# A change to a kernel

A Trainium2 kernel in Tile. Each change is traced through the code before it is run; then its result is given, and at the end why.

## The inputs

From the reference program:

~~~python
D_MODEL = 1024
BATCH = 1
SEQ = 512
DEPTH = 2
GRID_W = 64
CTX_LEN = 256
HEAD_DIM = 64
NA_HEADS = 8
NA_WIN_ROWS = 8
NA_WIN_COLS = 16
GQA_Q_HEADS = 8
GQA_KV_HEADS = 2
Q_BLOCK = 128
ROPE_THETA = 10000.0
ROPE_AXIS_DIM = HEAD_DIM // 2
NA_DIM = NA_HEADS * HEAD_DIM
GQA_Q_DIM = GQA_Q_HEADS * HEAD_DIM
GQA_KV_DIM = GQA_KV_HEADS * HEAD_DIM
ATT_SPLITS = (NA_DIM, 2 * NA_DIM, 3 * NA_DIM, 3 * NA_DIM + GQA_Q_DIM, 3 * NA_DIM + GQA_Q_DIM + GQA_KV_DIM)
ATT_IN = 3 * NA_DIM + GQA_Q_DIM + 2 * GQA_KV_DIM
RWKV_HEADS = 8
RWKV_HEAD = 64
RWKV_DIM = RWKV_HEADS * RWKV_HEAD
DECAY_LORA = 32
ICLR_LORA = 32
GATE_LORA = 96
RWKV_GN_EPS = 64e-5
RWKV_IN = 4 * RWKV_DIM
MLSTM_HEADS = 4
MLSTM_HEAD = 128
MLSTM_DIM = MLSTM_HEADS * MLSTM_HEAD
MLSTM_CHUNK = 64
MLSTM_IN = 4 * MLSTM_DIM + 4 * MLSTM_HEADS
REC_IN = RWKV_IN + MLSTM_IN
D_MIX = NA_DIM + GQA_Q_DIM
N_EXPERTS = 64
TOP_K = 6
EXPERT_FF = 256
SHARED_FF = 256
ROUTED_SCALE = 2.5
MOE_BLOCK = 128
N_REC_LAYERS = DEPTH // 2
~~~

The reference program's inputs, by name, type and shape:

~~~text
x: float32 [1, 512, 1024]
c: float32 [1, 1024]
ctx: float32 [1, 256, 1024]
c_ctx: float32 [1024]
ada_w: float32 [2, 1024, 6144]
ada_b: float32 [2, 6144]
ln_g: float32 [2, 2, 1024]
ln_b: float32 [2, 2, 1024]
mix_w_out: float32 [2, 1024, 1024]
att_w_in: float32 [1, 1024, 2304]
na_rpb: float32 [1, 8, 15, 31]
qk_gain: float32 [1, 2, 64]
rec_w_in: float32 [1, 1024, 4112]
rwkv_mu: float32 [1, 6, 512]
rwkv_w0: float32 [1, 2, 512]
rwkv_w1: float32 [1, 2, 512, 32]
rwkv_w2: float32 [1, 2, 32, 512]
rwkv_a0: float32 [1, 2, 512]
rwkv_a1: float32 [1, 2, 512, 32]
rwkv_a2: float32 [1, 2, 32, 512]
rwkv_g1: float32 [1, 512, 96]
rwkv_g2: float32 [1, 96, 512]
rwkv_kvec: float32 [1, 2, 512]
rwkv_rk: float32 [1, 8, 64]
rwkv_gn: float32 [1, 2, 512]
mlstm_gate_b: float32 [1, 4, 4]
mlstm_norm: float32 [1, 512]
moe_router: float32 [2, 1024, 64]
moe_bias: float32 [2, 64]
moe_w1: float32 [2, 64, 1024, 256]
moe_w3: float32 [2, 64, 1024, 256]
moe_w2: float32 [2, 64, 256, 1024]
shared_w1: float32 [2, 1024, 256]
shared_w3: float32 [2, 1024, 256]
shared_w2: float32 [2, 256, 1024]
~~~

## The kernel

This version passes the check below. Parts that the changes do not touch are left out, as marked.

~~~python
import functools
import itertools
import math
from contextlib import contextmanager
from contextlib import ExitStack
import numpy as np
import concourse.bass as bass
import concourse.tile as tile
from concourse import mybir
F32 = mybir.dt.float32
F32R = mybir.dt.float32r
BF16 = mybir.dt.bfloat16
I32 = mybir.dt.int32
AF = mybir.ActivationFunctionType
OP = mybir.AluOpType
AX = mybir.AxisListType
ENGINE = mybir.EngineType
PSUM = bass.MemoryType.PSUM
DRAM = bass.MemoryType.DRAM
D = 1024
KT = 8
NLAT = 512
# ... lines 23 to 56 left out
    off, parts, at = {}, [], 0
# ... lines 58 to 71 left out
    both = np.stack([c2, s2]).reshape(2, 4, 128, 64).transpose(2, 0, 1, 3)
# ... lines 73 to 75 left out
    row, col = t // 64, t % 64
# ... lines 77 to 94 left out
    both = [np.concatenate([strict[d], incl[d]], 1) for d in range(2)]
# ... lines 96 to 99 left out
    off, parts, at = {}, [], 0
# ... lines 101 to 110 left out
FIRST = 2
# ... lines 112 to 116 left out
def units_of(caps):
# ... lines 118 to 130 left out
    first, chains = [u for c in chains[:FIRST] for u in c], chains[FIRST:]
# ... lines 132 to 134 left out
        two = some[2].pop()
# ... lines 136 to 154 left out
EVEN_ODD = [0, 2, 4, 6, 1, 3, 5, 7]
def rec_layouts(g, a):
# ... lines 157 to 161 left out
        at = (0, 64, 32, 96)[n]
# ... lines 163 to 177 left out
    heads = lambda v: v.reshape(v.shape[:-1] + (8, 64))[..., EVEN_ODD, :].reshape(v.shape)
# ... lines 179 to 231 left out
    at = [[0, n, late[0] if late else 0.0, g] for g, n, *late in parts]
# ... lines 233 to 259 left out
    def tile(self, shape, dtype, name, tag=None, bufs=1):
        if name in self.pools:
            return self.pools[name](shape, dtype)
        n, tag = math.prod(shape[1:]), tag or name
        at = tag, self.count.get(tag, 0) % bufs
        self.count[tag] = self.count.get(tag, 0) + 1
        if at not in self.made:
            self.take(at, n)
        v = self.made[at][:shape[0], :n]
        if len(shape) > 2:
            v = v.rearrange("p (a b) -> p a b" if len(shape) == 3 else "p (a b c) -> p a b c",
                            **dict(zip("abc", shape[1:])))
        return v
class Kern:
    def __init__(self, tc, ins, out, es):
# ... lines 275 to 277 left out
        self.ps = es.enter_context(tc.tile_pool(name="ps", bufs=1, space=PSUM))
        self.dr = es.enter_context(tc.tile_pool(name="dr", bufs=1, space=DRAM))
# ... lines 280 to 283 left out
        for k, (at, n) in off.items():
# ... lines 285 to 291 left out
    def bank(self, shape=(128, 512), dtype=F32):
        return self.ps.tile(list(shape), dtype, name="pb", tag="pb", bufs=4)
    def pair(self, shape=(128, 1024), dtype=F32):
        return self.ps.tile(list(shape), dtype, name="pp", tag="pp", bufs=2)
    def copy(self, out, in_):
        self.flip ^= 1
        if self.flip:
            self.nc.scalar.copy(out, in_)
        else:
            self.nc.vector.tensor_copy(out, in_)
    last = None
    def crit(self, *a, **k):
        self.last = self.nc.tensor.matmul(*a, **k)
    def crit_t(self, *a, **k):
        self.last = self.nc.tensor.transpose(*a, **k)
# ... lines 307 to 330 left out
    def ada(self, layer, ns, pool, bufs):
        nc = self.nc
        p = self.bank((128, 256))
        for i, n in enumerate(ns):
            w = pool.tile([128, KT, 256], F32, name="ada_w", tag="ada_w", bufs=bufs)
            nc.sync.dma_start(w, self.i["ada_w"][layer, n])
            for a in range(2):
                for g in range(4):
                    nc.tensor.matmul(p[32 * g:32 * g + 32], self.cz[:, 4 * a + g, 30 - 2 * i:62 - 2 * i],
                                     w[:, 4 * a + g, :], start=i + a == 0, stop=i + 1 == len(ns) and a == 1,
                                     tile_position=(0, 32 * g), skip_group_check=True)
# ... lines 342 to 350 left out
        at = slice(ns[0], ns[-1] + 1, ns[1] - ns[0])
# ... lines 352 to 355 left out
        one = [i for i, n in enumerate(ns) if n // 4 in (1, 4)]
# ... lines 357 to 374 left out
        at = {n: v[:, k] for k, n in enumerate(names)}
# ... lines 376 to 393 left out
    def row(self, pool, layer, name, out=None):
# ... lines 395 to 398 left out
    def attention(self, mT):
# ... lines 400 to 403 left out
        hp = es.enter_context(tc.tile_pool(name="hT", bufs=1))
        h_hi = hp.tile([128, KT, NTOK], F32R, name="h_hi")
        h_lo = hp.tile([128, KT, NTOK], F32R, name="h_lo")
        wp = es.enter_context(tc.tile_pool(name="attw", bufs=1, reuse_waits="tile"))
# ... lines 408 to 422 left out
        ps = [self.bank((128, 256)) for t in range(2)]
        ps += [p[:, s] for p in (self.pair(), self.pair()) for s in (slice(0, 256), slice(512, 768))]
        with tc.tile_pool(name="ada", bufs=1, reuse_waits="tile") as adp:
# ... lines 426 to 518 left out
        bp = tc.alloc_tile_pool(name="gqa", bufs=1, reuse_waits="tile")
# ... lines 520 to 592 left out
            allsums[g] = ap.tile([128, 6, 2], F32, name="sums", tag="sums", bufs=3)
        def first(g, b, s):
# ... lines 595 to 600 left out
            S = self.pair((128, n))
# ... lines 602 to 609 left out
            P = Ps[g, b, s] = bp.tile([128, NTOK], F32, name="P", tag="P", bufs=4)
# ... lines 611 to 661 left out
        def vtiles(b):
            if b > 3:
                return [va[:, 4], va[:, 5]]
            lat = {0: [va[:, 0], va[:, 1]], 1: [vs[:, 0], vs[:, 1]], 2: [vs[:, 1], vs[:, 2]],
# ... lines 666 to 668 left out
        def na_first(g, b):
# ... lines 670 to 678 left out
            S = self.pair((128, 2, 512))
            P = Ps[g, b] = [np_.tile([128, 512], F32, name="P", tag="P", bufs=4) for s in range(2)]
# ... lines 681 to 722 left out
        nc.scalar.activation(few, sums, AF.Identity, scale=-1.0 / D, accum_out=v[:, 0:1])
# ... lines 724 to 728 left out
    def layer_tail(self, layer, mT, x_rows, finish, part=None, done=None):
# ... lines 730 to 733 left out
        with ExitStack() as es:
            ring = es.enter_context(tc.tile_pool(name="ring", bufs=1, reuse_waits="tile"))
# ... lines 736 to 826 left out
            last = {q: n for n, u in enumerate(units) for q, a, r in u}
            fresh_in = [[q for q, a, r in u if a == 0] for u in units] + [[]]
            order = [(q, k) for n, new in enumerate(fresh_in) for q, k in
# ... lines 830 to 839 left out
            with ExitStack() as es2:
# ... lines 841 to 853 left out
                first = loaded_part()
# ... lines 855 to 857 left out
                w = [weights(0, w0, first)]
# ... lines 859 to 861 left out
                sums = rp.tile([128, nt, 4], F32, name="sums")
# ... lines 863 to 906 left out
                if layer == 0:
                    sw0 = ring.tile([128, 2048], F32, name="sw0")
                    room = Room(ring.tile([128, 2048], F32, name="sw1"),
                                ada_w=lambda shape, dtype: ring.tile(shape, dtype, name="ada_w", tag="sw2"))
                    self.silu_c(room)
                    side = self.more_ada(((1, 16),), room, 1)
# ... lines 913 to 944 left out
            wp = es.enter_context(tc.tile_pool(name="experts", bufs=1, reuse_waits="tile"))
            def sort():
# ... lines 947 to 952 left out
                room = wp.tile([128, D], F32, name="ye", tag="ye", bufs=2)
                key = room[:, 0:128].rearrange("p (a e) -> p a e", a=2)
# ... lines 955 to 961 left out
                perm = room[:, 128:256]
# ... lines 963 to 966 left out
                for n, c in enumerate((pcol, col[:, 0:1])):
                    nc.tensor.matmul(po[:, n], c[0:NE].to_broadcast([NE, 128]), perm[0:NE, 0:NE], start=True, stop=True)
                nc.vector.tensor_copy(who[:, 0], po[0:1, 0])
                nc.vector.tensor_copy(who[:, 1].bitcast(I32), po[0:1, 0])
                nc.scalar.copy(cnt, po[:, 1])
# ... lines 972 to 974 left out
                gq = room[:, 256:256 + nt * NE].rearrange("p (t e) -> p t e", t=nt)
                nc.scalar.copy(rk, pq[:, :, 0])
                return gates(aux, pq[:, :, 1], gq)
            def slots(members, at):
                n = len(members)
                pl = self.bank((128, n, 6))
                for q, u in enumerate(members):
                    oh = wp.tile([128, nt, 128], BF16, name="oh", tag="oh", bufs=3)
                    for p, r, a, rk_of, aux_of in u:
                        nc.vector.tensor_tensor(oh[:, :, p:p + r], slot[:, None, a:a + r].to_broadcast([128, nt, r]),
                                                rk_of.to_broadcast([128, nt, r]), op=OP.is_equal)
                    cols = pieces([v[:2] for v in u])
                    for t in range(nt):
                        for m, s in cols:
                            nc.tensor.matmul(pl[s, q], oh[:, t, s], u[m][4][:, t], start=t == 0, stop=t == nt - 1,
                                             tile_position=(0, s.start))
# ... lines 991 to 1013 left out
            def side_by_side(out, x, parts, ws, start, stop):
                for m, s in pieces(parts):
                    nc.tensor.matmul(out[s], x[:, s], ws[m], start=start, stop=stop, tile_position=(0, s.start))
# ... lines 1017 to 1022 left out
            def gated(ph, gate):
# ... lines 1024 to 1029 left out
                self.copy(hT, pt)
                return hT
            def down(hT, parts, ws, idx):
# ... lines 1033 to 1041 left out
                else:
                    nc.scalar.copy(y[:, 0:512], py[:, 0:512])
# ... lines 1044 to 1047 left out
            def columns_of(xg):
                n = xg.shape[0]
                p = self.pair((128, KT, 128))[:, :, :n]
                for k in range(KT):
                    columns_of.last = nc.tensor.transpose(p[:, k], xg[:, k * 128:(k + 1) * 128], self.k_ident[:n, :n])
                out = wp.tile([128, KT, 128], F32, name="xT", tag="xT", bufs=2)[:, :, :n]
                nc.scalar.copy(out[:, 0:4], p[:, 0:4])
# ... lines 1055 to 1074 left out
            def shared(t):
# ... lines 1076 to 1091 left out
                self.copy(hT, pt)
# ... lines 1093 to 1105 left out
            def close(n):
                experts = units[n]
                down(todo.pop(n), parts[n], [thirds[q, 2] for q, a, r in experts], slot_of(n)[1])
                spent.update((q, 2) for q, a, r in experts if last[q] == n)
                load()
            while loaded < 5:
                q, k = order[loaded]
# ... lines 1113 to 1121 left out
            with tc.issue_after(columns_of.last.ins), tc.issue_after(sorted_.ins):
                xgs[2] = fetch(slot_of(2)[0])
            done_, begin = 0, 8
            for n, u in enumerate(units):
# ... lines 1126 to 1128 left out
                spent.update((q, k) for q, a, r in u if last[q] == n for k in (0, 1))
# ... lines 1130 to 1160 left out
            nc.vector.reduce_sum(oc[:, 0:1], le, axis=AX.X)
# ... lines 1162 to 1166 left out
            for n, k in enumerate((0, 2)):
                nc.tensor.matmul(pm[:, n], oc[:, k:k + 1].to_broadcast([128, 128]), self.k_ident, start=True, stop=True)
# ... lines 1169 to 1190 left out
            sums = wp.tile([128, nt], F32, name="sums")
# ... lines 1192 to 1215 left out
    def scratch(self, pool):
# ... lines 1217 to 1221 left out
        for n in range(2):
            for d, t0, t1 in ((self.rows[n], 4 if n else 6, 7), (self.acc[n], 0, 12)):
                for t in range(t0, t1, 2):
                    t2 = min(t + 2, t1)
                    nc.sync.dma_start(d[t * 128:t2 * 128].rearrange("(a p) d -> p a d", p=128),
                                      z[:, None, :].to_broadcast([128, t2 - t, D]))
                    yield
    def recurrent(self, x, new_mT, part, x_rows):
        tc, nc, i = self.tc, self.nc, self.i
        with ExitStack() as es:
            bp = es.enter_context(tc.tile_pool(name="rec", bufs=1, reuse_waits="tile"))
# ... lines 1233 to 1245 left out
            R = dict(
# ... lines 1247 to 1249 left out
                PL=bp.tile([128, 2, 12, 4], F32, name="PL"),
                bon=bp.tile([128, 8, 4], F32, name="bon"),
                L=self.dr.tile([2, 12, 128, 2048], F32, name="dL"),
                V=self.dr.tile([12, 2, 64, 256], F32, name="dV"),
# ... lines 1254 to 1256 left out
                R=self.dr.tile([2, 6, 2, 4, 128], F32, name="dR"),
            )
            with ExitStack() as es2:
                cells, last, hp, wp = self.rec_project(es2, x, R)
# ... lines 1261 to 1263 left out
                scan = self.rwkv_scan([sp.tile([128, 6144], F32, name=f"steps{n}") for n in range(2)], R)
                scan = functools.partial(scan, out=(sp, mT, Y))
                cells = then(cells, last(sp, mT))
# ... lines 1267 to 1277 left out
    def rec_project(self, es, x, R):
        tc, nc, i = self.tc, self.nc, self.i
        CT, LT = slice(0, NCTX), slice(NCTX, NTOK)
        hp = es.enter_context(tc.tile_pool(name="rhT", bufs=1))
# ... lines 1282 to 1299 left out
        fg, fb = (self.ln_cols[:, 0, 1, n, :, None].to_broadcast([128, KT, 2]) for n in range(2))
# ... lines 1301 to 1303 left out
        wp = es.enter_context(tc.tile_pool(name="rw", bufs=1, reuse_waits="tile"))
        with tc.tile_pool(name="rh", bufs=1, reuse_waits="tile") as rh:
# ... lines 1306 to 1323 left out
        def project(b, out, segs=(CT, LT)):
            pp = self.pair()
            at = {0: pp[:, 0:NCTX], NCTX: pp[:, 512:]}
            for k0 in (0, 4):
# ... lines 1328 to 1331 left out
                nc.scalar.copy(hi, w)
# ... lines 1333 to 1344 left out
        with tc.tile_pool(name="rt", bufs=1, reuse_waits="tile") as tp:
            self.rec_mixed(tp, project, mu2, nkv, low, k_, R)
        with tc.tile_pool(name="rb", bufs=1, reuse_waits="tile") as tp:
            W = self.rec_chunks(tp, low, up, kv2, wa2, r, k_, R)
            blocks = self.rec_others(tp, project, mu2, r, R)
            take = lambda n: (itertools.islice(blocks, n), n)
            order = [0, 1, 2, 5, 3, 4]
            at = lambda m: order[m] if 0 <= m < 6 else None
# ... lines 1353 to 1357 left out
            room = Room(*(hp.tile([128, n], F32, name="cells", tag=t) for n, t in
                          ((KT * NTOK, "h_hi"), (KT * NTOK, "h_lo"), (NTOK, "low"), (512, "up"))))
            for tag, n, bufs in (("ms", 2112, 2), ("mh", 2048, 1), ("mb", 1024, 2), ("me", 512, 2), ("neg", 256, 1)):
                for b in range(bufs):
                    room.take((tag, b), n)
            cells, last = self.mlstm(room, R)
            weave(W("invert", at(5)), W("bonus", at(5)), (itertools.islice(cells, CA), CA))
            weave(W("merge", at(5)), (itertools.islice(cells, CB), CB))
        return cells, last, hp, wp
    def out_ahead(self, hp, wp, mT, x1, x_rows):
        nc = self.nc
        rows = hp.tile([128, 3, D], F32, name="out_rows", tag="h_hi")
        for n, v in enumerate((self.vec[0]["fg"], self.vec[0]["fb"], self.vec[1]["g10"])):
            nc.sync.dma_start(rows[:, n], v.partition_broadcast(128))
# ... lines 1372 to 1381 left out
        for b in range(4):
            p = self.pair((128, 4, 256))
            for k0 in (0, 2):
# ... lines 1385 to 1388 left out
                for t in range(4):
                    s = slice(t * 128, t * 128 + 128)
                    with self.behind():
                        for k in range(2):
                            first = k0 + k == 0 and t % 2 == 0
                            for n, (a, v) in enumerate(((m_hi, hi), (m_hi, lo), (m_lo, hi))):
                                nc.tensor.matmul(p[:, t], a[:, k0 + k, s], v[:, k], start=first and n == 0,
                                                 stop=k0 + k == 3 and n == 2, skip_group_check=True)
# ... lines 1397 to 1399 left out
            for t in (0, 2):
                nc.vector.scalar_tensor_tensor(y, p[:, t:t + 2], 1.0 / ALPHA, g1[:, None, c].to_broadcast([128, 2, 256]),
# ... lines 1402 to 1404 left out
    def rec_mixed(self, tp, project, mu2, nkv, low, k_, R):
        nc, i = self.nc, self.i
        CT, LT = slice(0, NCTX), slice(NCTX, NTOK)
        def shifted(b, segs):
# ... lines 1409 to 1413 left out
            def out(sl, p):
                nc.scalar.copy(pad[:, at[sl.start]:at[sl.start] + sl.stop - sl.start], p)
# ... lines 1416 to 1434 left out
        gates = self.mlstm_gates(tp, G, R)
# ... lines 1436 to 1439 left out
        for j in range(4):
# ... lines 1441 to 1443 left out
            for n in (3, 4, 5):
# ... lines 1445 to 1449 left out
                else:
                    a = 64 * (n - 3)
                    for c in range(2):
                        nc.tensor.matmul(pl[c][a:a + 64], lw[:, j, a:a + 64], v[:, 384 * c:384 * c + 384],
                                         start=j == 0, stop=j == 3, tile_position=(0, a))
# ... lines 1455 to 1458 left out
        nc.scalar.activation(R["sg"], pg, AF.Sigmoid)
        hs = tp.tile([128, 2, 64], F32, name="heads")
        nc.vector.tensor_copy(hs, self.k_bsel[:, :, None].to_broadcast([128, 2, 64]))
        for j in range(4):
# ... lines 1463 to 1477 left out
            nc.sync.dma_start(R["K"][:, :, j * 128:(j + 1) * 128].rearrange("b p t -> p b t"),
# ... lines 1479 to 1481 left out
    def rec_others(self, tp, project, mu2, r, R):
        nc = self.nc
        CT, LT = slice(0, NCTX), slice(NCTX, NTOK)
        M = R["M"]
        def stage(name, n=NTOK):
            return tp.tile([128, NTOK + 4], F32, name=name, tag=name, bufs=2)[:, :n]
        def shifted(b, n, j, segs, dst):
# ... lines 1489 to 1493 left out
            yield from project(b, lambda sl, p: nc.scalar.copy(pad[:, at(sl)], p), segs)
# ... lines 1495 to 1502 left out
        def keep(at, n, v, c0=0):
            nc.sync.dma_start(M[c0:, :, at:at + n].rearrange("c p x -> p c x"), v)
        def by_token(src, dst):
            for t0 in (0, 3):
# ... lines 1507 to 1509 left out
                self.copy(dst[:, t0:t0 + 3], p)
# ... lines 1511 to 1513 left out
        for j in range(4):
# ... lines 1515 to 1517 left out
            for t0, src in ((0, got[0]), (2, got[1])):
# ... lines 1519 to 1522 left out
                self.copy(vt[:, t0:t0 + n, 0:128], p)
                yield
            for q in range(2):
                for s in range(2):
                    nc.sync.dma_start(R["V"][q::2, s, :, j * 64:(j + 1) * 64].rearrange("c p v -> p c v"),
                                      vt[64 * q:64 * q + 64, :, 64 * s:64 * s + 64])
        for h in range(4):
            kT = stage("mT")
            yield from project(20 + h, lambda sl, p: self.copy(kT[:, sl], p))
# ... lines 1532 to 1536 left out
            yield from project(24 + h, lambda sl, p: self.copy(vT[:, sl], p))
# ... lines 1538 to 1544 left out
            so = stage("mT")[:, :NLAT]
            yield from project(28 + h, lambda sl, p: self.copy(so, p), (LT,))
            nc.sync.dma_start(R["O"][:, :, 128 * h:128 * h + 128].rearrange("c p x -> p c x"), c6(so))
    def mlstm_gates(self, tp, G, R):
# ... lines 1549 to 1595 left out
        nc.vector.tensor_tensor(c6(ws), c6(g), mend[:, :, None].to_broadcast([64, 6, 128]), op=OP.subtract)
        nc.scalar.activation(ws, ws, AF.Exp)
        yield
        nc.vector.tensor_tensor(c6(wi), mst[:, :, None].to_broadcast([64, 6, 128]), c6(Mx), op=OP.subtract)
# ... lines 1600 to 1602 left out
        dR = R["R"]
# ... lines 1604 to 1607 left out
        C = R["C"]
        for n, src in enumerate((g, ws, m)):
# ... lines 1610 to 1612 left out
            self.copy(C[:, n], p)
            yield
        pw = self.bank((128, 8, 6))
        for hd in range(8):
            q = 32 * (hd // 4) + hd % 4
            nc.tensor.matmul(pw[:, hd], self.k_ident[0:64, q:q + 1].to_broadcast([64, 128]), wc, start=True, stop=True)
        nc.vector.tensor_copy(R["WC"], pw)
        yield
    def mlstm(self, tp, R):
        nc = self.nc
        C, WC, dR = R["C"], R["WC"], R["R"]
        neg = tp.tile([128, 2, 128], F32, name="neg")
        nc.sync.dma_start(neg, self.i["mlstm_order"])
        order = ([0, 1, 2, 3, 4, 5], [1, 0, 5, 4, 3, 2])
        H = tp.tile([128, 4, 4, 128], F32, name="mh")
        cn = [None, None]
        two = lambda p: p.rearrange("p (a b) -> p a b", a=2)[:, :, 0:258].rearrange("p a (h v) -> p a h v", h=2)
        h2 = lambda v: v.rearrange("p (a h) v -> p a h v", a=2)
        def cell(n, d):
            c, rs = order[d][n], slice(32 * d, 32 * d + 4)
            lat = c >= 2
            S = tp.tile([128, 2112], F32, name="ms", tag="ms", bufs=2)
            size = 2112 if lat else 1600
            nc.sync.dma_start(S[:, 0:size], R["M"][c, :, 0:size])
            part = lambda at, w: S[:, at:at + 4 * w].rearrange("p (h x) -> p h x", h=4)
            kt, v, kT, qT = part(0, 128), part(512, VW)[:, :, 0:129], part(1088, 128), part(1600, 128)
            if lat:
                B = tp.tile([128, 2, 4, 128], F32, name="mb", tag="mb", bufs=2)
                nc.sync.dma_start(B.rearrange("p a h t -> p (a h t)"),
                                  dR[d, c].rearrange("a h t -> (a h t)").partition_broadcast(128))
# ... lines 1643 to 1650 left out
                ps = self.pair((128, 8, 128))[:, 0:4]
                for h in range(4):
                    nc.tensor.matmul(ps[:, h], kT[:, h], qT[:, h], start=True, stop=True)
                nc.vector.tensor_tensor(e, e, ps, op=OP.mult)
# ... lines 1655 to 1665 left out
                inv = h2(dn[:, 1, :, None].to_broadcast([128, 4, 128]))
                if n <= 3:
                    nc.vector.tensor_tensor(h2(H[:, c - 2]), pn[:, :, :, 0:128], inv, op=OP.mult)
                else:
                    nc.vector.tensor_tensor(h2(e), pn[:, :, :, 0:128], inv, op=OP.mult)
                    nc.gpsimd.tensor_tensor(H[:, c - 2], H[:, c - 2], e, op=OP.add)
                yield
            if n < 5:
                wv = tp.tile([128, 4, 129], F32, name="wv", tag="wv", bufs=2)
                nc.gpsimd.tensor_tensor(wv, v, C[:, 1, c, rs, None].to_broadcast([128, 4, 129]), op=OP.mult)
                pc = two(self.pair())
                for h in range(4):
                    nc.tensor.matmul(pc[:, h // 2, h % 2], kt[:, h], wv[:, h], start=True, stop=True)
                new = tp.tile([128, 4, 129], F32, name="cn", tag=f"cn{d}", bufs=2)
                if n == 0:
                    nc.vector.tensor_copy(h2(new), pc)
                else:
                    nc.gpsimd.tensor_tensor(new, cn[d], WC[:, 4 * d:4 * d + 4, c, None].to_broadcast([128, 4, 129]),
                                            op=OP.mult)
                    nc.vector.tensor_tensor(h2(new), h2(new), pc, op=OP.add)
                cn[d] = new
                yield
        ss = tp.tile([128, 4, 4], F32, name="hs")
        def finish(t, nr, mT):
            sq = tp.tile([128, 4, 128], F32, name="me", tag="me", bufs=2)
# ... lines 1691 to 1696 stand in the diff
            nc.scalar.activation(ss[:, t], ss[:, t], AF.Sqrt)
# ... lines 1698 to 1704 stand in the diff
                nc.tensor.transpose(p[:, h], H[:, t, h], self.k_ident)
# ... lines 1706 to 1713 stand in the diff
    def rec_chunks(self, gp, low, up, kv2, wa2, r, k_, R):
        nc = self.nc
        LAM = -0.5 * math.exp(-0.5)
        mult, add = OP.mult, OP.add
        half = (slice(0, 64), slice(64, 128))
        reset = gp.tile([128, 512], F32, name="reset")
        nc.gpsimd.memset(reset, 1.0)
        nc.gpsimd.memset(reset[:, 0:512:64], 0.0)
        decay = [gp.tile([128, 4, 2, 65], F32, name=f"decay{d}") for d in range(2)]
        for d in range(2):
            nc.gpsimd.memset(decay[d][..., 64 * d], 1.0)
        T0 = gp.tile([128, 2, 2, 8, 64], F32, name="T0")
        nc.gpsimd.memset(T0, 0.0)
        flatA = self.dr.tile([2, 16 * 4160], F32, name="dA")
        flatT = self.dr.tile([4, 16 * 4160], F32, name="dT")
        def square(f, s):
            return f.rearrange("(m s x) -> m s x", s=2, x=4160)[:, s, 0:4096].rearrange("m (p t) -> p m t", p=64)
        def blocks(f):
            return f.rearrange("(p x) -> p x", x=1040)[:, 0:1024].rearrange("p (s t) -> p s t", t=64)[:, :, 0:16]
        for o in range(2):
            for d in range(2):
                for s in range(2):
                    nc.sync.dma_start(square(flatT[2 * o + d], s), T0[half[s], o, d])
# ... lines 1737 to 1739 left out
        def put(b, d, at, v):
# ... lines 1741 to 1743 left out
            dst = R["L"][d, 2 * b:2 * b + 2, :, at:at + n].rearrange("q p x -> p q x")
            nc.sync.dma_start(dst, v.rearrange("p q a t -> p q (a t)"))
        P = {}
        def prep(b, d):
            lat = b >= 2
            ts, ls = slice(128 * b, 128 * b + 128), slice(128 * b - NCTX, 128 * b - NCTX + 128)
            if d == 0:
                kk = tmp("kk")
                nc.sync.dma_start(flat(kk), R["K"][b])
# ... lines 1753 to 1755 left out
            ps = [self.bank((128, 4, 128)) for n in range(2)]
            for n in range(2):
                for j in range(4):
                    rg = 64 * n + 32 * d
                    self.crit(ps[n][:, j], up[rg:rg + 32, j * 128:(j + 1) * 128], low[rg:rg + 32, ts],
                                     start=True, stop=True, tile_position=(rg, 0))
            yield
            for n, dst in enumerate((sw, aa)):
                for j in range(4):
                    nc.scalar.activation(dst[:, j], ps[n][:, j], AF.Tanh, bias=wa2[:, n, d, j:j + 1], scale=0.5)
# ... lines 1766 to 1773 left out
            nc.scalar.activation(R["PL"][:, d, 2 * b:2 * b + 2].rearrange("p q j -> p j q"),
# ... lines 1775 to 1777 left out
            w = 128 if lat else 64
            ST = tmp("ST", 3, (128, 2, 2, 4, 128))
            ST = ST.rearrange("p q o j t -> p (q o j t)")[:, 0:16 * w].rearrange("p (q o j t) -> p q o j t",
                                                                                 q=2, o=2, j=4)
            BK = tmp("BK", 2, (128, 4, 2, 128))
            cj = lambda v: two(v).rearrange("p j c t -> p c j t")
            dj = lambda v: v.rearrange("p j c t -> p c j t")
            nc.vector.tensor_tensor(ST[:, :, 0, :, half[0]], dj(E1), cj(kk), op=mult)
            if lat:
                nc.gpsimd.tensor_tensor(ST[:, :, 0, :, half[1]], dj(E3), cj(r[:, :, ls]), op=mult)
# ... lines 1788 to 1795 left out
            nc.vector.tensor_tensor(BK[..., half[1]], two(ke), two(E2), op=mult)
            nc.vector.scalar_tensor_tensor(BK[..., half[0]], two(aa), -0.5, two(E2), op0=mult, op1=mult)
            P[b, d] = dict(ST=ST, BK=BK, kk=kk, ke=ke)
            yield
        def bonus(b):
# ... lines 1801 to 1809 left out
            for j in range(4):
                self.crit(pb[:, j], q2[:, j], self.k_bsel, start=True, stop=True)
            yield
            for q in range(2):
                for s in range(2):
                    nc.vector.tensor_copy(R["bon"][half[1 - s], 2 * (b - 2) + q], pb[half[q], :, s])
            yield
        def pairs(b, d):
            lat = b >= 2
            ST, BK = (P[b, d][n] for n in ("ST", "BK"))
            Aab = tmp("Aab", 4, (128, 2, 4, 64))
            Arb = tmp("Arb", 2, (128, 2, 4, 64)) if lat else None
            BT = tmp("BT", 2, (128, 2, 2, 4, 64))
            w = 128 if lat else 64
            for q in range(2):
                p = self.pair((128, 2, 4, 128))
                for j in range(4):
                    for o in range(2):
                        for s in range(2):
                            self.crit(p[half[s ^ o], o, j, 0:w], BK[half[s], j, q, half[o]], ST[half[s], q, 0, j],
                                      start=True, stop=True, tile_position=(64 * s, 64 * (s ^ o)))
                yield
                nc.scalar.copy(Aab[:, q], p[:, 0, :, half[0]])
                mask = self.k_both[:, d, 0:w]
                nc.vector.tensor_tensor(ST[:, q, 1], p[:, 1, :, 0:w], mask[:, None].to_broadcast([128, 4, w]), op=mult)
                if lat:
                    nc.vector.tensor_tensor(Arb[:, q], p[:, 0, :, half[1]],
                                            self.k_incl[:, d, None].to_broadcast([128, 4, 64]), op=mult)
                yield
            for s in range(2):
                nc.sync.dma_start(square(flatA[d], s), Aab[half[s]].rearrange("p c j t -> p (c j) t"))
            Ld = R["L"][d, 2 * b:2 * b + 2].rearrange("q p x -> p q x")
            at = 0 if lat else 512
            nc.sync.dma_start(Ld[half[0], :, at:at + 8 * w], ST[half[0]].rearrange("p q o j t -> p q (o j t)"))
            for o in range(2):
                a = at + 4 * w * (1 - o)
                nc.sync.dma_start(Ld[half[1], :, a:a + 4 * w], ST[half[1], :, o].rearrange("p q j t -> p q (j t)"))
            if lat:
                put(b, d, 1792, Arb)
            PL = R["PL"][:, d, 2 * b:2 * b + 2].rearrange("p q j -> p j q")
            nc.gpsimd.tensor_tensor(BK, BK, PL[:, :, :, None].to_broadcast([128, 4, 2, 128]), op=mult)
            yield
            for q in range(2):
# ... lines 1853 to 1855 left out
                nc.scalar.copy(BT[:, q].rearrange("p s j v -> p j s v"), p.rearrange("p j (s v) -> p j s v", s=2))
                yield
            nc.sync.dma_start(Ld[:, :, 1024:1280], BT[:, :, 0].rearrange("p q j v -> p q (j v)"))
            for s in range(2):
                nc.sync.dma_start(Ld[half[1 - s], :, 1280:1536], BT[half[s], :, 1].rearrange("p q j v -> p q (j v)"))
            P[b, d] = dict(A=Aab, kk=P[b, d]["kk"], ke=P[b, d]["ke"])
        def invert(b):
            As = tmp("As", 1, (128, 16, 16))
            Tb = tmp("Tb", 1, (128, 2, 16, 16))
            for d, dst in ((0, Tb[:, 1]), (1, As)):
                nc.sync.dma_start(dst[half[d]], blocks(flatA[d]))
# ... lines 1867 to 1870 left out
            for n in range(1, 16):
                pr = tmp("pr", 1, (128, 15, 16))[:, :n, :n]
                nc.vector.tensor_tensor(pr, T[:, 0:n, 0:n].rearrange("p m c -> p c m"),
                                        As[:, n, 0:n][:, None, :].to_broadcast([128, n, n]), op=mult)
                nc.vector.tensor_reduce(T[:, n, 0:n], pr, axis=AX.X, op=add)
# ... lines 1876 to 1878 left out
            for d in range(2):
                for o in range(2):
                    nc.sync.dma_start(blocks(flatT[2 * o + d]), Tb[half[d], o ^ d])
                for o in range(2):
                    for s in range(2):
                        nc.sync.dma_start(T0[half[s], o, d], square(flatT[2 * o + d], s))
# ... lines 1885 to 1887 left out
        def merged(b, d):
            Nm = P[b, d]["A"].rearrange("p c j t -> p (c j) t")
            nc.gpsimd.tensor_tensor(Nm, Nm, self.k_far[:, d, None].to_broadcast([128, 8, 64]), op=mult)
            yield
            def prod(l, r):
                p = self.bank((128, 8, 64))
                for m in range(8):
                    for s in range(2):
                        self.crit(p[half[s], m], l[half[s], m], r[half[s], m], start=True, stop=True,
                                         tile_position=(64 * s, 64 * s))
                return p
            Q, W1, TT = tmp("Q", 1, (128, 8, 64)), tmp("W1", 1, (128, 8, 64)), tmp("TT", 2, (128, 8, 64))
            nc.scalar.copy(Q, prod(Nm, T0[:, 0, d]))
            yield
            nc.vector.tensor_tensor(W1, prod(Q, T0[:, 1, d]), T0[:, 1, d], op=add)
            yield
            nc.scalar.copy(TT, prod(Q, W1))
            yield
            nc.vector.tensor_tensor(TT, prod(Q, TT), W1, op=add)
            put(b, d, 1536, TT.rearrange("p (q a) t -> p q a t", q=2))
            yield
        parts = dict(prep=(prep, 8), pairs=(pairs, 7), bonus=(bonus, 4), invert=(invert, 8), merge=(merge, 10))
        def part(name, *at):
            f, n = parts[name]
            return (iter(()), 1) if at[0] is None else (f(*at), n)
        return part
    def rwkv_scan(self, room, R):
        nc, i = self.nc, self.i
        mult, add = OP.mult, OP.add
# ... lines 1917 to 1934 stand in the diff
            lat = c >= 4
            L, V = ready.pop((n, d))
            w = 128 if lat else 64
            ST = L[:, 1024 - 8 * w:1024].rearrange("p (s j t) -> p s j t", s=2, j=4)
# ... lines 1939 to 1993 stand in the diff
                else:
                    nc.vector.tensor_tensor(y, y, px[:, 1], op=add)
                yield
        def finish(c, gp, mT, Y):
            if not late:
                late["g2"], late["gn"] = gp.tile([96, 512], F32, name="g2"), gp.tile([128, 2, 256], F32, name="gn")
                nc.sync.dma_start(late["g2"], i["rec_g2"])
                nc.sync.dma_start(late["gn"], i["rec_gn"])
            g2, gn = late["g2"], late["gn"]
            def tmp(name, shape=(128, 4, 64)):
                return gp.tile(list(shape), F32, name=name, tag=name, bufs=2)
            y = Y[:, c]
            V = tmp("vo")
            for s in range(2):
                nc.sync.dma_start(V[half[1 - s]], R["V"][c + 4, s].rearrange("p (j v) -> p j v", j=4))
            lt = slice(64 * c, 64 * c + 64)
            b4 = lambda v: v[:, :, None].to_broadcast([128, 4, 64])
            gr = gn.rearrange("p a (j v) -> p a j v", j=4)
            st = tmp("st", (128, 4, 4))
            mu, var = st[:, 0], st[:, 1]
            nc.vector.tensor_reduce(mu, y, axis=AX.X, op=add)
# ... lines 2015 to 2019 left out
            nc.vector.tensor_reduce(var, sq, axis=AX.X, op=add)
# ... lines 2021 to 2027 left out
            nc.vector.tensor_tensor(sq, V, b4(R["bon"][:, c]), op=mult)
# ... lines 2029 to 2031 left out
            for s in range(2):
                self.crit(pg[half[1 - s]], R["sg"][:, lt], g2[:, 256 * s:256 * s + 256], start=True, stop=True,
                                 tile_position=(0, 64 * (1 - s)))
            nc.vector.tensor_tensor(y, y, pg.rearrange("p (j v) -> p j v", j=4), op=mult)
            for s in range(2):
                o = half[1 - s]
# ... lines 2038 to 2041 left out
                self.copy(mT[:, 2 * s:2 * s + 2, lt], pt)
# ... lines 2043 to 2045 left out
        def at(n, out=None):
# ... lines 2047 to 2049 left out
def body(tc, ins, out):
    nc = tc.nc
    with ExitStack() as es:
# ... lines 2053 to 2059 left out
        def keep(room):
# ... lines 2061 to 2072 left out
        def part():
            return es1.enter_context(tc.tile_pool(name="part", bufs=1, side="right", reuse_waits="tile")).tile(
                [128, 4, D], F32, name="part")
        mT = k.recurrent(x, new_mT, lambda: parts.append(part()) or parts[0], rows_of(xs))
        def store(room):
            w = room()
# ... lines 2079 to 2098 left out
~~~

## The check

Each version is built for the chip and then run in the instruction-level simulator with its race detector on. The run must end, and the outputs must be finite and agree with the reference within bounds. A version can fail by a data race, a semaphore race, a deadlock, NaN or inf, wrong values, a read of memory that it has not written, or a refusal by the build. The simulator fills memory that was never written with NaN and refuses most reads of bytes that still belong to an earlier tile. Tile gives a tile its slot at its first write; tiles of one tag take their slots in the order in which the code first writes them, while other ready work may be reordered; a deadlock over slots is found when the kernel is built. The race detector takes semaphore waits and drains, with what follows from them, as order. Queue order serves between TensorE's matmuls and transposes, except in the row-tile case below; on another engine it does not order a compute instruction's write after an earlier compute instruction's read, whatever the distance. It also counts as data races, when nothing orders them, two engines on one PSUM bank and 32-partition quadrant, reads included; two matmuls from different row tiles of one tiling mode into one bank and quadrant; and two Pool instructions in which different Q7 cores both read or both write the same 16 partitions, the cores being counted from each operand's start partition. A wait on an engine's compute instruction covers its earlier compute instructions. Most reads of SBUF or PSUM bytes last written under another tensor's name are refused, padding included.

## Change 1, to the kernel above

~~~diff
--- before.py
+++ after.py
@@ -1691,6 +1691,7 @@
             so = tp.tile([128, 4, 128], F32, name="mso", tag="wv", bufs=2)
             nc.sync.dma_start(so, R["O"][t].rearrange("p (h t) -> p h t", h=4))
             nc.scalar.activation(so, so, AF.Sigmoid)
+            nc.gpsimd.tensor_tensor(so, so, nr[:, :, None].to_broadcast([128, 4, 128]), op=OP.mult)
             nc.scalar.activation(sq, H[:, t], AF.Square)
             nc.vector.tensor_reduce(ss[:, t], sq, axis=AX.X, op=OP.add)
             nc.vector.tensor_scalar(ss[:, t], ss[:, t], 1.0 / 128, 1e-6, op0=OP.mult, op1=OP.add)
@@ -1698,7 +1699,6 @@
             nc.vector.reciprocal(ss[:, t], ss[:, t])
             yield
             nc.vector.tensor_tensor(H[:, t], H[:, t], ss[:, t, :, None].to_broadcast([128, 4, 128]), op=OP.mult)
-            nc.gpsimd.tensor_tensor(H[:, t], H[:, t], nr.rearrange("p (h v) -> p h v", h=4), op=OP.mult)
             yield
             p = self.bank((128, 4, 128))
             for h in range(4):
@@ -1706,8 +1706,8 @@
             nc.vector.tensor_tensor(mT[:, 4:8, 128 * t:128 * t + 128], p, so, op=OP.mult)
             yield
         def last(pool, mT):
-            nr = pool.tile([128, 512], F32, name="nr")
-            nc.sync.dma_start(nr, self.i["rec_norm"][0].partition_broadcast(128))
+            nr = pool.tile([128, 4], F32, name="nr")
+            nc.sync.dma_start(nr, self.i["rec_norm"][0].rearrange("(h v) -> v h", h=4))
             for t in (1, 2, 0, 3):
                 yield from finish(t, nr, mT)
         return then(*(cell(n, d) for n in range(6) for d in range(2))), last
@@ -1917,18 +1917,17 @@
         half = (slice(0, 64), slice(64, 128))
         order = (list(range(12)), [3, 2, 1, 0] + list(range(11, 3, -1)))
         Ls = [[room[0][:, 0:2048], room[0][:, 2048:4096]], [room[0][:, 4096:6144], room[1][:, 0:2048]]]
-        Vs = [[room[1][:, at:at + 512].rearrange("p (s j v) -> p s j v", s=2, j=4)
-               for at in range(2048 + 1536 * d, 3584 + 1536 * d, 512)] for d in range(2)]
-        Xs, Ss = ([room[1][:, at + 256 * d:at + 256 * d + 256].rearrange("p (j v) -> p j v", j=4) for d in range(2)]
-                  for at in (5120, 5632))
+        four = lambda at: room[1][:, at:at + 256].rearrange("p (j v) -> p j v", j=4)
+        Vs, Zs = ([[four(at + 1024 * d), four(at + 256 + 1024 * d)] for d in range(2)] for at in (2048, 2560))
+        Xs, Us, Ss = ([four(at + 256 * d) for d in range(2)] for at in (4096, 4608, 5120))
         ready, late = {}, {}
         def load(n, d):
             c = order[d][n]
-            L, V = Ls[d][n % 2], Vs[d][n % 3]
+            L, V = Ls[d][n % 2], Vs[d][n % 2]
             at = slice(0, 2048) if c >= 4 else slice(512, 1792)
             nc.sync.dma_start(L[:, at], R["L"][d, c, :, at])
             for s in range(2):
-                nc.sync.dma_start(V[half[1 - s], s], R["V"][c, s].rearrange("p (j v) -> p j v", j=4))
+                nc.sync.dma_start(V[half[1 - s]], R["V"][c, s].rearrange("p (j v) -> p j v", j=4))
             ready[n, d] = L, V
         def step(n, d, Y):
             c = order[d][n]
@@ -1939,55 +1938,52 @@
             BT = L[:, 1024:1536].rearrange("p (s j t) -> p s j t", s=2, j=4)
             TT = L[:, 1536:1792].rearrange("p (j t) -> p j t", j=4)
             RB = L[:, 1792:2048].rearrange("p (j t) -> p j t", j=4)
-            if n == 0:
-                for s in range(2):
-                    nc.gpsimd.memset(V[half[s], s], 0.0)
             if n < 11:
                 load(n + 1, d)
+            Z, X, U, S = Zs[d][n % 2], Xs[d], Us[d], Ss[d]
+            heads = [(j, s) for j in range(4) for s in range(2)]
             px = self.bank((128, 2, 4, 64))
-            for h in range(8):
-                j, s = h // 2, h % 2
-                self.crit(px[half[s], 0, j], ST[:, s, j, half[0]], V[:, s, j], start=h < 2,
-                                 stop=not lat, tile_position=(0, 64 * s), skip_group_check=True)
-            yield
-            X, S = Xs[d], Ss[d]
-            self.copy(X, px[:, 0])
+            def read(o, first, last):
+                for at, V_ in ((1, V), (0, Z))[:1 if n == 0 else 2]:
+                    for j, s in heads:
+                        i_, o_ = s ^ at, s ^ o
+                        self.crit(px[half[o_], o, j], ST[half[i_], s, j, half[o]], V_[half[i_], j],
+                                  start=first and at == 1 and j == 0, stop=last and at == (n == 0),
+                                  tile_position=(64 * i_, 64 * o_), skip_group_check=True)
+            read(0, True, not lat)
+            yield
+            nc.vector.tensor_copy(X, px[:, 0])
             pu = self.bank((128, 4, 64))
-            for j in range(4):
-                for s in range(2):
-                    self.crit(pu[half[s], j], TT[half[s], j], X[half[s], j], start=True, stop=True,
-                                     tile_position=(64 * s, 64 * s))
-            if lat:
-                for h in range(8):
-                    j, s = h // 2, h % 2
-                    self.crit(px[half[1 - s], 1, j], ST[:, s, j, half[1]], V[:, s, j], start=False, stop=False,
-                                     tile_position=(0, 64 - 64 * s), skip_group_check=True)
-            yield
-            for s in range(2):
-                self.copy(V[half[s], s], pu[half[s]])
+            for j, s in heads:
+                self.crit(pu[half[s], j], TT[half[s], j], X[half[s], j], start=True, stop=True,
+                          tile_position=(64 * s, 64 * s))
             if n < 11:
                 ps = self.bank((128, 4, 64))
-                for j in range(4):
-                    for s in range(2):
-                        self.crit(ps[half[s], j], BT[:, s, j], V[:, s, j], start=True, stop=True,
-                                         tile_position=(0, 64 * s))
+                for j, s in heads:
+                    self.crit(ps[half[s], j], BT[half[1 - s], s, j], V[half[1 - s], j], start=j == 0, stop=False,
+                              tile_position=(64 * (1 - s), 64 * s), skip_group_check=True)
+            if lat:
+                read(1, False, False)
+            yield
+            nc.scalar.copy(U, pu)
+            if n < 11:
+                for j, s in heads:
+                    self.crit(ps[half[s], j], BT[half[s], s, j], U[half[s], j], start=False, stop=True,
+                              tile_position=(64 * s, 64 * s), skip_group_check=True)
                 yield
-                new = ready[n + 1, d][1]
-                for s in range(2):
-                    if n == 0:
-                        nc.vector.tensor_copy(new[half[s], s], ps[half[s]])
-                    else:
-                        nc.vector.tensor_tensor(new[half[s], s], S[half[s]], ps[half[s]], op=add)
-                PL = R["PL"][:, d, order[d][n + 1], :, None]
-                for s in range(2):
-                    nc.gpsimd.tensor_tensor(S[half[s]], new[half[s], s], PL[half[s]].to_broadcast([64, 4, 64]), op=mult)
+                new = Zs[d][(n + 1) % 2]
+                if n == 0:
+                    nc.vector.tensor_copy(new, ps)
+                else:
+                    nc.vector.tensor_tensor(new, S, ps, op=add)
+                if n < 10:
+                    PL = R["PL"][:, d, order[d][n + 1], :, None]
+                    nc.gpsimd.tensor_tensor(S, new, PL.to_broadcast([128, 4, 64]), op=mult)
                 yield
             if lat:
-                for j in range(4):
-                    for s in range(2):
-                        self.crit(px[half[1 - s], 1, j], RB[half[s], j], V[half[s], s, j],
-                                         start=False, stop=True, tile_position=(64 * s, 64 * (1 - s)),
-                                         skip_group_check=True)
+                for j, s in heads:
+                    self.crit(px[half[1 - s], 1, j], RB[half[s], j], U[half[s], j], start=False, stop=True,
+                              tile_position=(64 * s, 64 * (1 - s)), skip_group_check=True)
                 y = Y[:, c - 4]
                 if n <= 7:
                     self.copy(y, px[:, 1])
~~~

### Trace

1. The diff, hunk by hunk.
- `finish` of `mlstm`: a new GpSimd multiply of `so` (tag `wv`, [128,4,128]) by `nr`.
- The GpSimd multiply of `H[:, t]` by `nr` goes.
- `last`: `nr` shrinks from [128,512] to [128,4], loaded as `(h v) -> v h`.
- `rwkv_scan` layout: `Vs` becomes two [128,4,64] views per direction; `Zs`, `Us` are new; `Xs`, `Ss` move within `room[1]`.
- `load`: `Vs[d][n % 2]`, destination `V[half[1 - s]]`.
- `step`: the memsets go; the K=128 matmuls into `px` and `ps` (tag `pb`) split into K=64 matmuls with row positions 0 and 64; the copy into `X` is now always on VectorE, and `U` and `Z` are new views to write.

2. Is `nr` on the right axis after the move? The final line is `tensor_tensor(mT[:, 4:8, ...], p, so, op=OP.mult)`, where `p[:, h]` is the transpose of `H[:, t, h]`. So `p` and `so` have the channel v on partitions, h next, tokens last. `nr[v, h]` broadcast over tokens is the factor that formerly multiplied `H` along its free (h v) axis. The product commutes, so the values agree. Both operands are SBUF, legal for GpSimd, and the DMA writes `nr` before its first read.

3. Is the new `nr` DMA accepted? The source view `v h` has a last dim of step 128 elements. The Trainium skill, "DMA: Bandwidth & Descriptors", says a strided last dim lowers to one descriptor per element: 512 here, 32 per engine, far under 65,535. Whether the builder objects to such a source the Trainium skill does not say; this stays an open risk, not a finding.

4. Do the new views of `room[1]` overlap? `Ls[1][1]` holds columns 0:2048. `Vs`: d=0 at 2048, 2304; d=1 at 3072, 3328. `Zs`: d=0 at 2560, 2816; d=1 at 3584, 3840, ending at 4096. `Xs` 4096, 4352; `Us` 4608, 4864; `Ss` 5120, 5376, ending at 5632 of 6144. All are disjoint and in bounds.

5. Who writes each view before it is read?
- `V`: two DMAs cover partitions 64:128 (s=0) and 0:64 (s=1).
- `Z`: at n=0 the slice `[:1 ...]` drops the Z term. Step 0 writes `Zs[d][1]`; step 1 reads `Zs[d][1]` and writes `Zs[d][0]`; step 11 reads `Zs[d][1]`, written in step 10.
- `S`: written in steps 0 to 9, read in steps 1 to 10, so the `n < 10` guard drops only an unread write.
- `U`: copied from `pu`, all 128 partitions, before the U terms of `ps` and the `RB` matmuls.
- `load(n + 1, d)` writes slot (n+1)%2 while step n reads slot n%2; the last readers of the overwritten slot were traced in step n-1 of the same direction.
No unwritten read appears.

6. Do the accumulation flags give the old sums? In `read(0, True, ...)`, `start` is set for `at == 1 and j == 0`, once for each s. With o=0 the output half is `o_ = s`, so quadrants 0-1 and 2-3 of the bank are each cleared once. The Trainium skill, "PSUM — Partial Sum Buffer", states that a start clears the bits over the whole bank on the quadrants written, and that later matmuls overwrite on a clear bit and add on a set one. So j=1..3 overwrite, the Z pass adds, `read(1, False, False)` overwrites columns 256:512 on its V pass and adds on its Z pass, and `RB` adds. In `ps`, `start=j == 0` clears each half, the V terms overwrite and the U terms add. In `px` the old K=128 product over `V[:, s]` equals the Z term on `half[s]` plus the V term on `half[1 - s]`; in `ps` it equals the U term on `half[s]` plus the V term on `half[1 - s]`. The arithmetic holds.

7. Which row tile writes which quadrants of `px`? `tile_position=(64 * i_, 64 * o_)` with `i_ = s ^ at`, `o_ = s ^ o`. All are 64-row, 64-column tiles, one tiling mode, and `px` is [128,2,4,64] fp32, 2 KiB, one bank.
- n=0, o=0, V pass only: s=0 is row 64 into partitions 0:64; s=1 is row 0 into partitions 64:128. Each half has one row tile.
- n=1, V pass: the same. Z pass (`at` = 0): s=0 is row 0 into partitions 0:64; s=1 is row 64 into 64:128.
So from n=1 each half of the bank is written by row tile 64 and by row tile 0, with `start=False` onto the same columns.

8. Does a wait separate the two passes in `read`? The sequence at n=1 ends the V pass with (j=3, s=0) row 64 into 0:64 and (j=3, s=1) row 0 into 64:128, then begins the Z pass with (j=0, s=0) row 0 into 0:64. No `yield` and no other engine's access to `px` lies between. The Z pass waits on the VectorE write of `Zs[d][1]` in step 0, which follows step 0's `ps` matmuls, all earlier than step 1's V pass; that wait cannot cover them. The same PSUM page warns that different row tiles may not write one bank together and that software must synchronise them. Tile gives these two TensorE instructions queue order only, and the detector does not accept queue order across row tiles of one tiling mode in one bank and quadrant. The pair is unordered.

9. How did the passing code avoid this? Its first `px` matmuls were K=128 at `(0, 64 * s)`, a different tiling mode from the K=64 `RB` matmuls, and in `pu` and the `RB` group each half had a single row tile. The change is what puts two row tiles on one half.

10. The `ps` bank at n=0: the V terms write `ps[half[s]]` from row `64 * (1 - s)`, the U terms from row `64 * s`. Is this ordered? The U terms wait on `nc.scalar.copy(U, pu)`, which waits on the `pu` matmuls. The V terms are traced after `pu`, so that wait covers `pu` and what came earlier in the TensorE queue, not the V terms. Unless the scheduler happens to place all V terms ahead of the last `pu` matmul, this pair is also unordered, already at step 0 of each direction.

11. Latent steps, first at n=4: `read(1, ...)` gives `o_ = s ^ 1`; the V pass has `i_ = o_`, the Z pass and `RB` have the opposite row. More mixed row tiles on each half.

12. Slots of `pb`: a step allocates `px`, `pu`, `ps`, three as before, but `ps` is now taken one stage earlier, while `pu` is live. `pu` is freed by the copy to `U`, which needs neither `ps` nor a further slot. The interleaving of directions and cells is in lines left out, so a cycle over the four slots is not established.

13. Weighing. Layout, first writes and sums close. The build risks of steps 3 and 12 rest on unseen lines or unstated builder behaviour. The row-tile conflict of step 8 is certain on every schedule from n=1, and that of step 10 is likely even earlier. The forecast is a data race on a PSUM bank between matmuls of row tiles 0 and 64.

Verdict before the run: it fails with a data race (chance of passing: 9 in 100).

### Result

The version failed with a data race.

~~~text
PsumBankConflict: PSUM bank conflict (core 0): PE WRITE(pb_17074) and the earlier PE WRITE(pb_17074) both use PSUM bank 3, partitions 0-31, and nothing orders them: the earlier instruction is PE instruction #10059 and engine PE is only synchronized with PE instructions through #10052. PSUM collision: two Tensor Engine matmuls from different row tiles (stationary operands at SBUF partitions 64 and 0, tiling mode 64x64) write the same PSUM bank quadrant (partitions 0-63 and 0-63) without ordering. The PE array runs different row tiles of one tiling mode concurrently; on trn2 this is NRT error 1004 (PSUM_COLLISION) at 4 or more fp32 columns per matmul and silently wrong sums at 1-2 columns.
Prior Instruction I-17081 :  PE Matmult out=[dt.float32@pb_17074_set+192:[[256, 64], [1, 64]]] in=[dt.float32@steps1_17023_set+395456:[[6144, 64], [1, 64]], dt.float32@steps0_17022_set+394432:[[6144, 64], [1, 64]]] start_tensor_calc=False stop_tensor_calc=False tile_size=(64, 64) tile_position=(64, 0)  update:S[PE_49]+=7
Current Instruction I-17110 :  PE Matmult wait:S[Activation_49]>=1121 out=[dt.float32@pb_17074_set:[[256, 64], [1, 64]]] in=[dt.float32@steps1_17023_set+4608:[[6144, 64], [1, 64]], dt.float32@steps0_17022_set+1024:[[6144, 64], [1, 64]]] start_tensor_calc=False stop_tensor_calc=True tile_size=(64, 64) tile_position=(0, 0) 
~~~

## Trying a fix

Step 10 of the trace found this fault. I-17081 is the V term j=3, s=0 of `ps` at step 0: output +192, row tile 64, PE #10059. I-17110 is the U term j=0, s=0: output +0, row tile 0. Its Activation wait reaches only #10052. Step 8 names the same slip in `px`.

~~~diff
--- before.py
+++ after.py
@@ -1919,5 +1919,6 @@
         Ls = [[room[0][:, 0:2048], room[0][:, 2048:4096]], [room[0][:, 4096:6144], room[1][:, 0:2048]]]
         four = lambda at: room[1][:, at:at + 256].rearrange("p (j v) -> p j v", j=4)
-        Vs, Zs = ([[four(at + 1024 * d), four(at + 256 + 1024 * d)] for d in range(2)] for at in (2048, 2560))
+        Vs = [[room[1][:, at:at + 512].rearrange("p (s j v) -> p s j v", s=2, j=4)
+               for at in (2048 + 1024 * d, 2560 + 1024 * d)] for d in range(2)]
         Xs, Us, Ss = ([four(at + 256 * d) for d in range(2)] for at in (4096, 4608, 5120))
         ready, late = {}, {}
@@ -1928,5 +1929,5 @@
             nc.sync.dma_start(L[:, at], R["L"][d, c, :, at])
             for s in range(2):
-                nc.sync.dma_start(V[half[1 - s]], R["V"][c, s].rearrange("p (j v) -> p j v", j=4))
+                nc.sync.dma_start(V[half[1 - s], s], R["V"][c, s].rearrange("p (j v) -> p j v", j=4))
             ready[n, d] = L, V
         def step(n, d, Y):
@@ -1941,28 +1942,29 @@
             if n < 11:
                 load(n + 1, d)
-            Z, X, U, S = Zs[d][n % 2], Xs[d], Us[d], Ss[d]
+            X, U, S = Xs[d], Us[d], Ss[d]
             heads = [(j, s) for j in range(4) for s in range(2)]
             px = self.bank((128, 2, 4, 64))
-            def read(o, first, last):
-                for at, V_ in ((1, V), (0, Z))[:1 if n == 0 else 2]:
-                    for j, s in heads:
-                        i_, o_ = s ^ at, s ^ o
-                        self.crit(px[half[o_], o, j], ST[half[i_], s, j, half[o]], V_[half[i_], j],
-                                  start=first and at == 1 and j == 0, stop=last and at == (n == 0),
-                                  tile_position=(64 * i_, 64 * o_), skip_group_check=True)
-            read(0, True, not lat)
+            def read(o, stop):
+                for j, s in heads:
+                    o_ = s ^ o
+                    rows, at = (half[1 - s], 64 * (1 - s)) if n == 0 else (slice(0, 128), 0)
+                    self.crit(px[half[o_], o, j], ST[rows, s, j, half[o]], V[rows, s, j],
+                              start=o == 0 and j == 0, stop=stop,
+                              tile_position=(at, 64 * o_), skip_group_check=True)
+            read(0, not lat)
             yield
             nc.vector.tensor_copy(X, px[:, 0])
-            pu = self.bank((128, 4, 64))
-            for j, s in heads:
-                self.crit(pu[half[s], j], TT[half[s], j], X[half[s], j], start=True, stop=True,
-                          tile_position=(64 * s, 64 * s))
             if n < 11:
                 ps = self.bank((128, 4, 64))
                 for j, s in heads:
-                    self.crit(ps[half[s], j], BT[half[1 - s], s, j], V[half[1 - s], j], start=j == 0, stop=False,
+                    self.crit(ps[half[s], j], BT[half[1 - s], s, j], V[half[1 - s], s, j], start=j == 0, stop=False,
                               tile_position=(64 * (1 - s), 64 * s), skip_group_check=True)
+            pu = self.bank((128, 4, 64))
+            with self.tc.issue_after(self.last.ins):
+                for j, s in heads:
+                    self.crit(pu[half[s], j], TT[half[s], j], X[half[s], j], start=True, stop=True,
+                              tile_position=(64 * s, 64 * s))
             if lat:
-                read(1, False, False)
+                read(1, False)
             yield
             nc.scalar.copy(U, pu)
@@ -1972,12 +1974,15 @@
                               tile_position=(64 * s, 64 * s), skip_group_check=True)
                 yield
-                new = Zs[d][(n + 1) % 2]
-                if n == 0:
-                    nc.vector.tensor_copy(new, ps)
-                else:
-                    nc.vector.tensor_tensor(new, S, ps, op=add)
+                new = ready[n + 1, d][1]
+                for s in range(2):
+                    if n == 0:
+                        nc.vector.tensor_copy(new[half[s], s], ps[half[s]])
+                    else:
+                        nc.vector.tensor_tensor(new[half[s], s], S[half[s]], ps[half[s]], op=add)
                 if n < 10:
                     PL = R["PL"][:, d, order[d][n + 1], :, None]
-                    nc.gpsimd.tensor_tensor(S, new, PL.to_broadcast([128, 4, 64]), op=mult)
+                    for s in range(2):
+                        nc.gpsimd.tensor_tensor(S[half[s]], new[half[s], s], PL[half[s]].to_broadcast([64, 4, 64]),
+                                                op=mult)
                 yield
             if lat:
~~~

With the V terms issued before `pu`, the wait on the copy to `U` covers them. From step 1 `px` is read by K=128 matmuls, as in the passing kernel; at step 0 each half keeps one row tile. The V slots end at column 4096, where `Xs` begins. No memset returns, since step 0 skips the unwritten halves. The main risks are `ps` taking its slot before `pu` among four, and the untested `nr` path. Success looks likely. Chance of passing: 80 in 100.

The patched version passed the check.

The run confirms that the patched version passes the simulator's check; it was not run on a chip. The patch cures the fault and mends `px` too. From step 1 it gives up that bank's 64-row split, and with it the separate `Z` slots and the whole-width `Z` and `S` updates. The 64-row split of `ps` stays. The run does not separate the new order in the code from the `issue_after` edge. "`px` is read by K=128 matmuls" should say written. "At step 0" is likely: the operand's slot shows only an even step.

## Why change 1 failed

The Trainium skill, "PSUM — Partial Sum Buffer", gives the rule: matmuls from different row tiles of one tiling mode may not write one bank and quadrant without synchronisation. Before the change each block of `ps` was written once, over 128 rows at `(0, 64 * s)`. A chip is exposed too: the page reports error 1004 from 4 columns and these write 64, though whether this pair overlaps in time is not run.

The trace in hindsight. The forecast was right, and step 10, with the tiles it lists for `ps`, decides the case.

Step 13 rested the verdict on step 8's `px` pair, "certain on every schedule". That relied on trace order for "all earlier than step 1's V pass", and no message shows the pair. Tile may reorder ready work, so the code alone does not prove "cannot cover them" in step 8 or "every schedule" in step 13. The patched version lacks it, and step 11's mix, since from step 1 its `ST` matmuls span 128 rows.

The doubts of steps 3 and 12 are settled for the build: it accepted the strided `nr` load and found no slot deadlock, also with `ps` first written before `pu`. The patched version keeps the `nr` change and passed, which bears out step 2 in the simulator.

To carry over. When matmuls of one tiling mode write one PSUM bank, whatever their columns, list the row position of every writer per quadrant. Splitting a 128-row matmul into two 64-row ones is one way to get two row tiles there. Check that the wait between two groups from different row tiles covers the last matmul of the first group, either directly or through a later TensorE matmul or transpose; a wait on an earlier one does not.
